# A change to a kernel

A Trainium2 kernel in raw Bass. Each change is traced through the code before it is run; then its result is given, and at the end why.

## The inputs

From the reference program:

~~~python
D_MODEL = 1024
BATCH = 1
SEQ = 256
DEPTH = 2
CHUNK = 64
Q_BLOCK = 128
RMS_EPS = 1e-6
LN_EPS = 1e-5
ROPE_THETA = 500000.0
ROPE_FRACTION = 4
DIFF_HEADS = D_MODEL // 256
DIFF_HEAD_DIM = 64
DIFF_WIDTH = DIFF_HEADS * 2 * DIFF_HEAD_DIM
CONV_CHANNELS = D_MODEL - DIFF_WIDTH
CONV_WIDTH = 31
SSM_CHANNELS = D_MODEL // 4
SSM_GROUP = 16
SSM_GROUPS = SSM_CHANNELS // SSM_GROUP
SSM_STATE = 64
DT_MIN = 1e-3
DT_MAX = 1e-1
MLA_V_DIM = 128
MLA_HEADS = (D_MODEL - SSM_CHANNELS) // MLA_V_DIM
MLA_NOPE_DIM = 128
MLA_ROPE_DIM = 64
MLA_Q_RANK = D_MODEL // 4
MLA_KV_RANK = D_MODEL // 8
MLA_ROPE_THETA = 10000.0
D_FF = -(-8 * D_MODEL // (3 * 256)) * 256
EVEN_IN = 3 * DIFF_WIDTH + 2 * CONV_CHANNELS
ODD_IN = SSM_CHANNELS + MLA_Q_RANK + MLA_KV_RANK + MLA_ROPE_DIM
GRID_W = 64
CTX_LEN = 256
HEAD_DIM = 64
NA_HEADS = 8
NA_WIN_H = 8
NA_WIN_W = 16
GQA_Q_HEADS = 8
GQA_KV_HEADS = 2
GQA_REP = GQA_Q_HEADS // GQA_KV_HEADS
NA_WIDTH = NA_HEADS * HEAD_DIM
EPS = 1e-6
def setup_inputs(seed=0):
    out = dict(first_inputs(seed))
    for name, value in second_inputs(seed + 1).items():
        if name != "x":
            out[name + "_2"] = value
    return out
def setup_inputs(seed=0):
    import zlib
    import numpy as np
    out = dict(_drawn_inputs(seed))
    spreads = {}
    factors = {'l0_mix_post': 2.814,
     'l0_subln': 3.302,
     'l0_conv_ln_g': 3.852,
     'l0_conv_ln_b': 3.678,
     'l0_ffn_pre': 3.1,
     'l0_ffn_post': 4.4,
     'l1_mix_pre': 4.204,
     'l1_mix_post': 5.059,
     'l1_a_re': 8.0,
     'l1_a_im': 2.829,
     'l1_log_dt': 3.027,
     'l1_b_re': 4.218,
     'l1_b_im': 3.778,
     'l1_c_re': 3.853,
     'l1_c_im': 4.103,
     'l1_b_glu': 8.0,
     'l1_q_norm': 8.0,
     'l1_kv_norm': 5.542,
     'l1_ffn_pre': 4.02,
     'l1_ffn_post': 6.093,
     'b_mod_2': 5.56,
     'norm1_2': 8.0,
     'na_rpb_2': 8.0,
     'q_gain_2': 8.0,
     'k_gain_2': 8.0,
     'norm2_2': 5.361,
     'final_norm_2': 2.82}
    for name, (base, spread) in spreads.items():
        noise = np.random.default_rng([zlib.crc32(name.encode()), seed]).standard_normal(out[name].shape)
        drawn = base * np.exp(spread * noise) if base else spread * noise
        out[name] = __import__('jax').numpy.asarray(drawn.astype(out[name].dtype))
    for name, factor in factors.items():
        out[name] = (out[name] * factor).astype(out[name].dtype)
    return out
~~~

## The kernel

This version passes the check below. Parts that the changes do not touch are left out, as marked.

~~~python
from contextlib import ExitStack
import numpy as np
import concourse.bass as bass
from concourse import mybir
F32 = mybir.dt.float32
F32R = mybir.dt.float32r
I32 = mybir.dt.int32
ALU = mybir.AluOpType
ACT = mybir.ActivationFunctionType
AX_X = mybir.AxisListType.X
P = 128
D = 1024
SEQ = 256
TT = SEQ // P
KD = D // P
FF = -(-8 * D // (3 * 256)) * 256
HALF = 1024
RING = 6
GU_W = 256
FF_STEPS = FF // GU_W
GU_CH = KD * 2 * GU_W // HALF
DN_CH = GU_W // P
# ... lines 23 to 26 left out
SSM_C, SSM_T, SSM_J = D // 4, (D // 4) // P, 8
# ... lines 28 to 117 left out
           "w_ffn_in_2", "w_ffn_out_2"]
class Plan:
# ... lines 120 to 125 stand in the diff
        tiles, col, rows = [], 0, w.shape[0] // P
        for n, width in enumerate(widths):
            col = at[n] if at else col
            step = min(rows, {512: 2, 256: 4, 192: 4, 384: 2}[width])
            parts = []
            for k in range(0, rows, step):
                self.source[self.count] = (w, k, step, col, width)
                parts.append((self.count, k, step))
                self.count += 1
            tiles.append((col, width, parts))
            col += width
        self.tiles[name] = tiles
        if counted:
            self.tile_no[name] = self.evacuated
            self.evacuated += len(tiles)
    def ffn(self, name, gate, up, down):
        self.order.append(name)
# ... lines 143 to 148 stand in the diff
def build(nc, a, out):
# ... lines 150 to 163 stand in the diff
        if n == "c1":
            plan.gemm("in_c1", w_in2[l], [512, 512, 256], at=[512, 1024, 2048])
            continue
        plan.gemm(f"in_{n}", w_in2[l], [512] * 4 + [256] + [512] * 4)
# ... lines 168 to 172 left out
    FFNS = [n for n in plan.order if n.startswith("ffn")]
    split_at, n_split = {}, 0
# ... lines 175 to 177 left out
        split_at[n] = n_split
# ... lines 179 to 193 left out
    with ExitStack() as stack:
        def sb(name, shape, dt=F32, st=stack):
            return st.enter_context(nc.sbuf_tensor(name, shape, dt))
        def sem(name):
            return stack.enter_context(nc.semaphore(name))
        raw = sb("raw", [P, RING, HALF])
        wh = sb("wh", [P, RING, HALF], F32R)
        wl = sb("wl", [P, RING, HALF], F32R)
        X = sb("X", [P, TT, D])
        Y = sb("Y", [P, TT, D])
        xh = sb("xh", [P, KD, SEQ], F32R)
        xl = sb("xl", [P, KD, SEQ], F32R)
        xf = sb("xf", [P, 2, 512])
# ... lines 207 to 210 left out
        mod = sb("mod", [P, 2, 4, 12, 2])
        hh = sb("hh", [P, DN_CH, SEQ], F32R)
        hl = sb("hl", [P, DN_CH, SEQ], F32R)
        small = sb("small", [P, 400])
# ... lines 215 to 222 stand in the diff
        def view(phase, *shape, at=None):
            n = int(np.prod(shape))
# ... lines 225 to 251 left out
        sg1, h1 = view("ff1", TT, GU_W), view("ff1", TT, GU_W)
# ... lines 253 to 290 left out
        bank = [stack.enter_context(nc.psum_tensor(f"bank{i}", [P, 512], F32)) for i in range(8)]
        scratch, modbank = bank[6], bank[7]
# ... lines 293 to 296 left out
        def V_(name, k=None):
            s, e = VCOL[name]
            return vec[:, s:e] if k is None else vec[:, s + k:s + k + 1]
        def R_(name):
            return row[:, RCOL[name][0]:RCOL[name][1]]
        ident = C_("ident")
# ... lines 303 to 307 left out
        def words(t):
            return t.bitcast(F32)
# ... lines 310 to 314 left out
        zero, eps6, eps5 = scalars(1), scalars(1), scalars(1)
# ... lines 316 to 322 left out
        nscale, csilu, gcol = scalars(8), scalars(16), scalars(8)
# ... lines 324 to 326 left out
        con_in, vec_in, row_in, b_in, c_in, glu_in = (sem(n) for n in ("con_in", "vec_in", "row_in", "b_in", "c_in", "glu_in"))
        x_in, ctx_in, gain_in, fgain_in, bias_in = (sem(n) for n in ("x_in", "ctx_in", "gain_in", "fgain_in", "bias_in"))
        out_stored = sem("out_stored")
        raw_loaded = [sem(f"raw_loaded{i}") for i in range(RING)]
        hi_ready, lo_ready, chunk_used = sem("hi_ready"), sem("lo_ready"), sem("chunk_used")
        const_set = sem("const_set")
        norm_ss, norm_std, norm_xn = sem("norm_ss"), sem("norm_std"), sem("norm_xn")
        norm_tr, norm_xt, xt_split = sem("norm_tr"), sem("norm_xt"), sem("xt_split")
        evac = sem("evac")
# ... lines 336 to 342 stand in the diff
        qk_tr, qk_ev, sc_done, max_done, exp_done, w_done = (sem(n) for n in ("qk_tr", "qk_ev", "sc_done", "max_done", "exp_done", "w_done"))
        wt_tr, wt_ev, pv_done, o_sq, o_std, o_norm, o_tr = (sem(n) for n in ("wt_tr", "wt_ev", "pv_done", "o_sq", "o_std", "o_norm", "o_tr"))
        u_tr, u_ev, conv_y, conv_mean, conv_sq, conv_var, conv_std, conv_xc, conv_z = (
            sem(n) for n in ("u_tr", "u_ev", "conv_y", "conv_mean", "conv_sq", "conv_var", "conv_std", "conv_xc", "conv_z"))
        lat_ss, lat_std, lat_xn, lat_tr, lat_ev = (sem(n) for n in ("lat_ss", "lat_std", "lat_xn", "lat_tr", "lat_ev"))
        ssm_ut, ssm_uev, mla_rope, mla_tr, mla_ev = (sem(n) for n in ("ssm_ut", "ssm_uev", "mla_rope", "mla_tr", "mla_ev"))
        bu_done, bu_taken, x_state, y_state, y_skip, z_gelu, z_glu, z_sig = (
            sem(n) for n in ("bu_done", "bu_taken", "x_state", "y_state", "y_skip", "z_gelu", "z_glu", "z_sig"))
        at_sc, at_max, at_exp, at_p, at_tr, at_ev, at_pv, at_y = (
            sem(n) for n in ("at_sc", "at_max", "at_exp", "at_p", "at_tr", "at_ev", "at_pv", "at_y"))
# ... lines 353 to 366 left out
        def _(sp):
            sp.dma_start(X[:, 0, :], a["x"][0:P, :]).then_inc(x_in, 16)
            sp.dma_start(X[:, 1, :], a["x"][P:SEQ, :]).then_inc(x_in, 16)
# ... lines 370 to 377 stand in the diff
                dst = raw[:, j % RING, 0:rows * width].rearrange("p (k n) -> p k n", k=rows)
                src = w[k * P:(k + rows) * P, col:col + width].rearrange("(k p) n -> p k n", p=P)
                if rows > 1:
                    h = rows // 2
                    parts = [(dst[:, 0:h], src[:, 0:h]), (dst[:, h:], src[:, h:])]
                else:
                    h = width // 2
                    parts = [(dst[:, :, 0:h], src[:, :, 0:h]), (dst[:, :, h:], src[:, :, h:])]
# ... lines 386 to 393 left out
            def load_down(slot, down, r):
                for at in (0, D // 2):
                    sp.dma_start(raw[:, slot, at:at + D // 2], down[bass.ds(r, P), at:at + D // 2])\
                      .then_inc(raw_loaded[slot], 16)
            def load_ffn(name, between=None):
                j0 = plan.first[name]
                gate, up, down = plan.source[name]
                for c in range(GU_CH):
                    slot_free(j0 + c)
# ... lines 403 to 412 stand in the diff
                            load_down(j % RING, down, i * GU_W + (c - GU_CH) * P)
                for c in range(DN_CH):
                    j = j0 + FF_CH - DN_CH + c
                    slot_free(j)
                    load_down(j % RING, down, FF - GU_W + c * P)
            def load_bias(l):
                sp.wait_ge(xt_split, split_at["m_c0" if l == 0 else "m_x0"] + 4)
                for h in range(NAH):
                    for half, dr in ((0, 5), (1, 4)):
                        at = (l * NAH + h) * RPB_R * RPB_C + dr * RPB_C + RPB_C // 2 - 63
# ... lines 423 to 429 stand in the diff
                    sp.wait_ge(res_done, TT)
                    for i, w in enumerate(("c_re", "c_im")):
                        sp.dma_start(cz[i], a[w].rearrange("p (j c) -> p j c", j=SSM_J)).then_inc(c_in, 16)
# ... lines 433 to 444 left out
            sp.wait_ge(xt_split, n_split)
            sp.dma_start(fgain, a["post"][4:5, :].broadcast_to([P, D])).then_inc(fgain_in, 16)
            for t in range(TT):
                sp.wait_ge(fin, t + 1)
                sp.dma_start(out[t * P:(t + 1) * P, :], Y[:, t, :]).then_inc(out_stored, 16)
            sp.wait_ge(out_stored, 16 * TT)
        def size(j):
            return plan.source[j][2] * plan.source[j][4]
        @block.gpsimd
# ... lines 454 to 460 stand in the diff
                j0 = plan.first[name]
                if name.startswith("ffn"):
# ... lines 463 to 472 stand in the diff
        def _(act):
# ... lines 474 to 479 stand in the diff
                    if j >= RING:
                        act.wait_ge(chunk_used, j - RING + 1)
                    nc.scalar.activation(wh[:, s, 0:n], raw[:, s, 0:n], ACT.Copy).then_inc(hi_ready, 1)
                at[0] = max(at[0], end)
            def ahead(job):
                hi_until(plan.end(job) + RING)
            steps = [0]
            def step(ins):
                steps[0] += 1
                ins.then_inc(act_step, 1)
            def settle():
                act.wait_ge(act_step, steps[0])
            def prepare_roots():
# ... lines 493 to 499 stand in the diff
                    ready(t)
                    if TT * n + t:
                        act.wait_ge(norm_ss, TT * n + t)
                    nc.scalar.activation(xf.rearrange("p a b -> p (a b)"), src[:, t, :], ACT.Square,
                                         accum_out=sumsq[:, t:t + 1]).then_inc(norm_ss, 1)
# ... lines 505 to 510 stand in the diff
                    if pair >= 2:
                        act.wait_ge(xt_split, split_at[name] + pair - 1)
                    for k in (2 * pair, 2 * pair + 1):
                        c = 256 * (k % 2)
                        nc.scalar.activation(xf[:, pair % 2, c:c + 256], banks[pair][:, c:c + 256], ACT.Identity,
                                             scale=scale(k), bias=shift(k)).then_inc(norm_xt, 1)
# ... lines 517 to 550 left out
            def residual_done(name, t):
                act.wait_ge(res_done, TT * res_no[name] + t + 1)
            def ffn(name, sg):
                f, j0 = FFNS.index(name), plan.first[name]
                hi_until(j0 + RING)
                hi_until(j0 + RING + GU_CH)
                def silu():
                    for t in range(TT):
                        nc.scalar.activation(sg[:, t, :], gub[t][:, 0:GU_W], ACT.Silu).then_inc(silu_ready, 1)
                act.wait_ge(chunk_used, j0 + GU_CH)
                silu()
                j1 = j0 + RING + GU_CH
                with act.Fori(0, FF_STEPS - 2) as i:
                    def hi_in_loop(j):
                        s = j % RING
                        act.wait_ge(raw_loaded[s], i * 32 + 32 * (j // RING + 1))
                        act.wait_ge(chunk_used, i * RING + (j - RING + 1))
                        nc.scalar.activation(wh[:, s, :], raw[:, s, :], ACT.Copy).then_inc(hi_ready, 1)
                    for c in range(GU_CH):
                        hi_in_loop(j1 + c)
                    act.wait_ge(chunk_used, i * RING + (j1 + GU_CH - RING))
                    silu()
                    for c in range(GU_CH, RING):
                        hi_in_loop(j1 + c)
                at[0] = j1 + (FF_STEPS - 2) * RING
                hi_until(j0 + FF_CH)
                act.wait_ge(chunk_used, j0 + FF_CH - 2 * DN_CH)
# ... lines 578 to 587 stand in the diff
            nc.scalar.activation(lamp, lamp, ACT.Exp).then_inc(lam_e, 1)
            act.wait_ge(disc_v, 1)
            nc.scalar.activation(mag, t8a, ACT.Exp).then_inc(disc_a, 1)
            nc.scalar.activation(sn, th, ACT.Sin).then_inc(disc_a, 1)
            nc.scalar.activation(hs, th, ACT.Sin, scale=0.5).then_inc(disc_a, 1)
# ... lines 593 to 604 left out
            for b in range(4):
                act.wait_ge(b_tr, b + 1)
                for i in range(2):
                    nc.scalar.activation(bt[i][:, 2 * b:2 * b + 2, :],
                                         scratch[:, 256 * i:256 * i + 256].rearrange("p (a b) -> p a b", a=2),
                                         ACT.Copy).then_inc(b_ev, 1)
            for qb in range(2):
# ... lines 612 to 614 left out
                for i in range(2 * DHEADS):
                    b = (bank[4 + i // per], bank[i // per])[qb]
# ... lines 617 to 636 stand in the diff
            for c in range(CONV_T):
# ... lines 638 to 647 stand in the diff
            nc.scalar.activation(lsd[:, 0:2], lsq[:, 0:2], ACT.Sqrt, scale=1.0 / 256, bias=eps6).then_inc(lat_std, 1)
            nc.scalar.activation(lsd[:, 2:4], lsq[:, 2:4], ACT.Sqrt, scale=1.0 / 128, bias=eps6).then_inc(lat_std, 1)
            act.wait_ge(lat_tr, 1)
            for k in range(3):
                nc.scalar.activation(xf[:, k // 2, 256 * (k % 2):256 * (k % 2) + 256],
                                     bank[k // 2][:, 256 * (k % 2):256 * (k % 2) + 256], ACT.Identity,
                                     scale=V_("q_norm", k) if k < 2 else V_("kv_norm", 0), bias=zero).then_inc(lat_ev, 1)
# ... lines 655 to 657 left out
            for b in range(8):
# ... lines 659 to 666 left out
                else:
                    nc.scalar.activation(qrT[:, 2, :], bank[1][:, 0:256], ACT.Copy).then_inc(mla_ev, 1)
# ... lines 669 to 675 stand in the diff
                    g = u0 + u
# ... lines 677 to 683 left out
                for u in range(n_units):
# ... lines 685 to 691 left out
                    nc.scalar.activation(pT[:, h % 2, 0:n, (u % 2) * P:(u % 2) * P + P],
# ... lines 693 to 699 stand in the diff
            act.wait_ge(z_glu, 1)
            for c in range(SSM_T):
# ... lines 702 to 708 stand in the diff
                return mod[:, l, k % 4, 2 * which + k // 4, s:s + 1]
            def mod_norm(name, s, l, shift, ready):
# ... lines 711 to 766 left out
        def _(dve):
            v = nc.vector
            steps = [0]
            def step(ins):
                steps[0] += 1
                ins.then_inc(dve_step, 1)
            def settle(back=0):
                dve.wait_ge(dve_step, steps[0] - back)
            def split(k, n, src, done):
                h = xh[:, k:k + n, :]
                shaped = src.rearrange("p (a b) -> p a b", a=n)
                step(v.tensor_copy(h, shaped))
                settle()
                v.tensor_tensor(xl[:, k:k + n, :], shaped, words(h), ALU.subtract).then_inc(done, 1)
            def row_norm(name, src):
                n = norm_no[name]
                for t in range(TT):
                    dve.wait_ge(norm_std, TT * n + t + 1)
                    step(v.reciprocal(rstd[:, t:t + 1], std[:, t:t + 1]))
                    settle()
                    v.tensor_scalar(Y[:, t, :], src[:, t, :], rstd[:, t:t + 1], None, ALU.mult).then_inc(norm_xn, 1)
                for pair in range(KD // 2):
                    dve.wait_ge(norm_xt, KD * n + 2 * pair + 2)
                    split(2 * pair, 2, xf[:, pair % 2, :], xt_split)
            def tile_done(name, i):
                dve.wait_ge(chunk_used, plan.tiles[name][i][2][-1][0] + 1)
            def take(name, i, put):
                tile_done(name, i)
                width = plan.tiles[name][i][1]
# ... lines 796 to 831 left out
            def ffn(name, sg, h):
                f = FFNS.index(name)
                def hidden(i):
                    for t in range(TT):
                        dve.wait_ge(silu_ready, i * TT + (f * FF_STEPS * TT + t + 1))
                        v.tensor_tensor(h[:, t, :], sg[:, t, :], gub[t][:, GU_W:], ALU.mult).then_inc(h_ready, 1)
                    dve.wait_ge(hid_tr, i + (f * FF_STEPS + 1))
                    src = scratch[:, :].rearrange("p (a b) -> p a b", a=DN_CH)
                    v.tensor_copy(hh[:, :, :], src).then_inc(hid_split, 1)
                    dve.wait_ge(hid_split, i * 2 + (2 * f * FF_STEPS + 1))
                    v.tensor_tensor(hl[:, :, :], src, words(hh)[:, :, :], ALU.subtract).then_inc(hid_split, 1)
                with dve.Fori(0, FF_STEPS) as i:
                    hidden(i)
            def spread(t, *shape):
                return t.broadcast_to([P, *shape])
            step(v.memset(zero, 0.0))
            step(v.memset(eps6, 1e-6))
# ... lines 849 to 856 stand in the diff
            settle()
            v.engine_nop().then_inc(const_set, 1)
            row_norm("mix0", X)
            dve.wait_ge(row_in, 16)
# ... lines 861 to 870 stand in the diff
            step(v.tensor_tensor(th, li, dt, ALU.mult))
# ... lines 872 to 1031 left out
            v.tensor_tensor(yc, yc, mean, ALU.subtract).then_inc(conv_xc, 1)
# ... lines 1033 to 1038 left out
            v.tensor_tensor(yc, yc, spread(xf[:, 1, 0:SEQ].unsqueeze(1), CONV_T, SEQ), ALU.mult).then_inc(conv_xc, 1)
            for pair in range(2):
# ... lines 1041 to 1048 stand in the diff
                for c in range(4):
# ... lines 1050 to 1058 stand in the diff
            take("in1", 0, lambda t, p: v.tensor_copy(proj[:, t, 0:512], p))
            take("in1", 1, lambda t, p: v.tensor_copy(proj[:, t, 512:704], p))
            dve.wait_ge(evac, plan.tile_no["in1"] + 2)
            parts = [(256, 512), (512, 640)]
# ... lines 1063 to 1131 left out
            for j in range(SSM_J):
# ... lines 1133 to 1159 left out
                v.scalar_tensor_tensor(out=xs[:, j % 2, 1, :], in0=zz[:, 1, SEQ:], scalar=-1.0, in1=zz[:, 0, SEQ:],
                                       op0=ALU.mult, op1=ALU.subtract).then_inc(x_state, 1)
            dve.wait_ge(y_state, SSM_J)
            dve.wait_ge(x_state, 2 * SSM_J)
# ... lines 1164 to 1166 left out
                ins.then_inc(y_skip, 1) if c == SSM_T - 1 else step(ins)
            dve.wait_ge(z_sig, SSM_T)
# ... lines 1169 to 1177 stand in the diff
                return mod[:, l, :, 2 * which:2 * which + 2, s].rearrange("p b a -> p a b")
# ... lines 1179 to 1253 left out
            def half_block(s, l):
# ... lines 1255 to 1257 left out
                tiles = [1, 2, 4] if name == "c1" else range(9)
# ... lines 1259 to 1283 left out
                if s == XS:
                    dve.wait_ge(bias_in, 16 * 2 * NAH * (l + 1))
                    rows = bias.rearrange("p h d u -> p (h d) u")
# ... lines 1287 to 1325 left out
            for t in range(TT):
                v.scalar_tensor_tensor(out=Y[:, t, :], in0=X[:, t, :], scalar=rstd[:, t:t + 1], in1=fgain, op0=ALU.mult,
                                       op1=ALU.mult).then_inc(fin, 1)
        @block.tensor
# ... lines 1330 to 1337 stand in the diff
                return mm(dst, x_hi, w_lo, start=False, stop=last, skip_group_check=True)
            def x_ready(name, pairs=4):
                pe.wait_ge(xt_split, split_at[name] + pairs)
            def column_tile(name, i, shift=0, x_name=None):
# ... lines 1342 to 1344 left out
                _, width, parts = plan.tiles[name][i]
                for j, k0, rows in parts:
# ... lines 1347 to 1350 left out
                    for r in range(rows):
                        k = k0 + r
                        first, last = k == 0, j == parts[-1][0] and r == rows - 1
                        w = slice(r * width, (r + 1) * width)
                        for t in range(TT):
                            x = slice(t * P, t * P + P)
                            ins = product(bank[2 * (q % 3) + t][:, 0:width], xh[:, shift + k, x], xl[:, shift + k, x],
                                          wh[:, s, w], wl[:, s, w], first, last)
                    ins.then_inc(chunk_used, 1)
# ... lines 1360 to 1382 stand in the diff
                    for t in range(TT):
                        ins = tr(b[:, 256 * i + P * t:256 * i + P * t + P], src(i, t), ident)
                ins.then_inc(done, 1)
            def rows_turn(name):
                n = norm_no[name]
# ... lines 1388 to 1402 stand in the diff
                        for r in range(2):
                            k = 2 * c + r
                            w = slice(r * 512, r * 512 + 512)
# ... lines 1406 to 1409 left out
                        ins.then_inc(chunk_used, 1)
# ... lines 1411 to 1414 left out
                    turn(scratch, lambda c, t: h[:, t, c * P:c * P + P], hid_tr)
                def down(j, i=None, step=0, first=False, last=False):
# ... lines 1417 to 1424 stand in the diff
                            for t in range(TT):
                                x = slice(t * P, t * P + P)
                                ins = product(accb[n][t][:, :], hh[:, c, x], hl[:, c, x], wh[:, s, w], wl[:, s, w],
# ... lines 1428 to 1433 stand in the diff
                down(j1 + GU_CH, first=True)
                hidden_turn(step=1)
# ... lines 1436 to 1482 left out
            for b in range(4):
                if b:
                    pe.wait_ge(b_ev, 2 * b)
                turn(scratch, lambda i, t: bbar[i][:, 2 * b + t, :], b_tr)
            pe.wait_ge(qk_ev, 4)
            for qb in range(2):
                n, per = ((P, 4), (SEQ, 2))[qb]
                for i in range(2 * DHEADS):
                    h, c = i % DHEADS, slice(64 * (i // DHEADS), 64 * (i // DHEADS) + 64)
                    b = bank[(4 if qb == 0 else 0) + i // per][:, (i % per) * n:(i % per) * n + n]
                    mm(b, qkT[c, h, qb * P:qb * P + P], qkT[c, DHEADS + h, 0:n], start=True, stop=False,
# ... lines 1494 to 1501 stand in the diff
            ins.then_inc(wt_tr, 1)
            pe.wait_ge(w_done, 2)
# ... lines 1504 to 1510 stand in the diff
                    for kc in range(qb + 1):
                        w = w0T[:, h, :] if qb == 0 else w1T[:, 2 * h + kc, :]
# ... lines 1513 to 1522 stand in the diff
                    x = src[:, c, :] if at == 0 else src[:, c * SEQ:(c + 1) * SEQ]
# ... lines 1524 to 1538 stand in the diff
                    ins = tr(bank[k // 2][:, 256 * (k % 2) + P * t:256 * (k % 2) + P * t + P],
                             proj[:, t, 256 + k * P:256 + k * P + P], ident)
            ins.then_inc(lat_tr, 1)
# ... lines 1542 to 1547 stand in the diff
                    pe.wait_ge(mla_ev, b - 5)
                def src(i, t):
# ... lines 1550 to 1575 left out
            def drive(j):
                if j >= 3:
                    pe.wait_ge(bu_taken, j - 2)
                for i in range(2):
                    ins = mm(bank[j % 3][:, SEQ * i:SEQ * i + SEQ], bt[i][:, j, :], uT1[:, j // 4, :], start=True, stop=True,
                             skip_group_check=True)
                ins.then_inc(bu_done, 1)
# ... lines 1583 to 1589 stand in the diff
                mm(y, cz[1][:, j, :], xs[:, j % 2, 1, :], start=False, stop=j % 4 == 3, skip_group_check=True)\
# ... lines 1591 to 1597 stand in the diff
                for k in range(SSM_T):
# ... lines 1599 to 1611 stand in the diff
                if n % 2:
# ... lines 1613 to 1617 left out
            def half_block(s, l):
# ... lines 1619 to 1625 left out
                for b, (what, half) in enumerate(banks):
                    if b == 6:
                        pe.wait_ge(qt_ev, qt_at[name] + 1)
                    def src(i, t):
# ... lines 1630 to 1694 left out
~~~

## The check

Each version is built for the chip and then run in the instruction-level simulator with its race detector on. The run must end, and the outputs must be finite and agree with the reference within bounds. A version can fail by a data race, a semaphore race, a deadlock, NaN or inf, wrong values, a read of memory that it has not written, or a refusal by the build. The simulator fills memory that was never written with NaN and refuses most reads of bytes that still belong to an earlier tile.

## Change 1, to the kernel above

~~~diff
--- before.py
+++ after.py
@@ -120,6 +120,7 @@
     def __init__(self):
         self.count, self.tiles, self.order, self.first, self.source = 0, {}, [], {}, {}
         self.tile_no, self.evacuated = {}, 0
+        self.whole, self.mod_taken, self.mod_end = [], [0, 0], [0, 0]
     def gemm(self, name, w, widths, counted=True, at=None):
         self.order.append(name)
         self.first[name] = self.count
@@ -143,6 +144,18 @@
         self.first[name] = self.count
         self.source[name] = (gate, up, down)
         self.count += FF_CH
+    def modulation(self, name, l, w, n):
+        self.order.append(name)
+        self.first[name] = self.count
+        for _ in range(n):
+            tile, part = divmod(self.mod_taken[l], KD // 2)
+            self.source[self.count] = (w, 2 * part, 2, 512 * tile, 512)
+            self.whole.append(self.count)
+            self.mod_taken[l] += 1
+            self.count += 1
+        self.mod_end[l] = self.count
+    def split(self, end):
+        return end - sum(j < end for j in self.whole)
     def end(self, name):
         at = self.order.index(name) + 1
         return self.first[self.order[at]] if at < len(self.order) else self.count
@@ -150,14 +163,24 @@
     plan = Plan()
     w_in2, w_mod = a["w_in_2"], a["w_mod_2"]
     plan.gemm("in0", a["l0_w_in"], [512] * 5)
-    plan.gemm("mod0", w_mod[0], [512] * 12, counted=False)
+    for name, n in (("mod0_scores", 4), ("mod0_rows", 4), ("mod0_values", 4), ("mod0_conv", 30)):
+        plan.modulation(name, 0, w_mod[0], n)
     plan.gemm("out0", a["l0_w_out"], [512] * 2)
+    plan.modulation("mod0_norm", 0, w_mod[0], 6)
     plan.ffn("ffn0", a["l0_w_gate"], a["l0_w_up"], a["l0_w_down"])
+    plan.modulation("mod1_in", 1, w_mod[1], 4)
     plan.gemm("in1", a["l1_w_in"], [512, 192])
+    plan.modulation("mod1_lat", 1, w_mod[1], 3)
     plan.gemm("uq", a["l1_w_uq"], [384] * 3)
     plan.gemm("ukv", a["l1_w_ukv"], [512] * 3)
-    plan.gemm("mod1", w_mod[1], [512] * 12, counted=False)
+    plan.modulation("mod1_rope", 1, w_mod[1], 5)
+    for j in range(SSM_J):
+        plan.modulation(f"mod1_ssm{j}", 1, w_mod[1], 2)
+    plan.modulation("mod1_gelu", 1, w_mod[1], 10)
+    plan.modulation("mod1_glu", 1, w_mod[1], 3)
     plan.gemm("out1", a["l1_w_out"], [512] * 2)
+    plan.modulation("mod1_norm", 1, w_mod[1], 7)
+    assert plan.mod_taken == [48, 48]
     plan.ffn("ffn1", a["l1_w_gate"], a["l1_w_up"], a["l1_w_down"])
     for s, l in ((CTX, 0), (XS, 0), (CTX, 1), (XS, 1)):
         n = f"{'cx'[s]}{l}"
@@ -215,8 +238,7 @@
         ones, avg = sb("ones", [P, P]), sb("avg", [P, P])
         arena = sb("arena", [P, ARENA])
         with ExitStack() as first:
-            ch = sb("ch", [P, KD, P + 22], F32R, first)
-            cl = sb("cl", [P, KD, P + 22], F32R, first)
+            cw = sb("cw", [P, KD, P + 22], F32, first)
         extra = sb("extra", [P, TT * D])
         C = extra[:, :].rearrange("p (t d) -> p t d", t=TT)
         used = {}
@@ -336,7 +358,7 @@
         y_half, res_ss, res_sum, res_std, res_done = (sem(n) for n in ("y_half", "res_ss", "res_sum", "res_std", "res_done"))
         silu_ready, h_ready, hid_tr, hid_split = sem("silu_ready"), sem("h_ready"), sem("hid_tr"), sem("hid_split")
         dve_step, act_step = sem("dve_step"), sem("act_step")
-        c_silu, c_split, disc_a, disc_v, b_bar, b_tr, b_ev = (sem(n) for n in ("c_silu", "c_split", "disc_a", "disc_v", "b_bar", "b_tr", "b_ev"))
+        c_silu, c_set, disc_a, disc_v, b_bar, b_tr, b_ev = (sem(n) for n in ("c_silu", "c_set", "disc_a", "disc_v", "b_bar", "b_tr", "b_ev"))
         lam_p, lam_e = sem("lam_p"), sem("lam_e")
         mod_row, mod_tr, mod_ready = sem("mod_row"), sem("mod_tr"), sem("mod_ready")
         glu_sig, glu_done, rope_done = sem("glu_sig"), sem("glu_done"), sem("rope_done")
@@ -370,8 +392,10 @@
             sp.dma_start(con[:, :], a["consts"]).then_inc(con_in, 16)
             sp.dma_start(vec[:, :], a["vecs"]).then_inc(vec_in, 16)
             def slot_free(j):
-                if j >= RING:
-                    sp.wait_ge(lo_ready, j - RING + 1)
+                if j >= RING and j - RING in plan.whole:
+                    sp.wait_ge(chunk_used, j - RING + 1)
+                elif j >= RING:
+                    sp.wait_ge(lo_ready, plan.split(j - RING + 1))
             def load(j):
                 w, k, rows, col, width = plan.source[j]
                 slot_free(j)
@@ -403,10 +427,12 @@
                     load_gu((j0 + c) % RING, gate, up, c, 0)
                 if between:
                     between()
+                if j0 - 1 in plan.whole:
+                    sp.wait_ge(chunk_used, j0)
                 with sp.Fori(0, FF_STEPS - 1) as i:
                     for c in range(GU_CH + DN_CH):
                         j = j0 + GU_CH + c
-                        sp.wait_ge(lo_ready, i * RING + (j - RING + 1))
+                        sp.wait_ge(lo_ready, i * RING + plan.split(j - RING + 1))
                         if c < GU_CH:
                             load_gu(j % RING, gate, up, c, i * GU_W + GU_W)
                         else:
@@ -423,7 +449,7 @@
                         src = bass.AP(a["rpb"].tensor, at, [[1, 64], [RPB_C, 6], [1, 64]])
                         sp.dma_start(bias[64 * half:64 * half + 64, h, :, :], src).then_inc(bias_in, 16)
             def load_ctx():
-                sp.wait_ge(chunk_used, plan.end("mod1"))
+                sp.wait_ge(chunk_used, plan.mod_end[1])
                 sp.dma_start(C[:, :, :], a["ctx"].rearrange("(t p) d -> p t d", p=P)).then_inc(ctx_in, 16)
             for name in plan.order:
                 if name == "in1":
@@ -454,7 +480,7 @@
         def _(pool):
             def lo(j, n):
                 s = j % RING
-                pool.wait_ge(hi_ready, j + 1)
+                pool.wait_ge(hi_ready, plan.split(j + 1))
                 nc.gpsimd.tensor_tensor(wl[:, s, 0:n], raw[:, s, 0:n], words(wh)[:, s, 0:n], ALU.subtract)\
                   .then_inc(lo_ready, 1)
             for name in plan.order:
@@ -463,10 +489,10 @@
                     with pool.Fori(0, FF_STEPS) as i:
                         for c in range(RING):
                             s = (j0 + c) % RING
-                            pool.wait_ge(hi_ready, i * RING + (j0 + c + 1))
+                            pool.wait_ge(hi_ready, i * RING + plan.split(j0 + c + 1))
                             nc.gpsimd.tensor_tensor(wl[:, s, :], raw[:, s, :], words(wh)[:, s, :], ALU.subtract)\
                               .then_inc(lo_ready, 1)
-                else:
+                elif j0 not in plan.whole:
                     for j in range(j0, plan.end(name)):
                         lo(j, size(j))
         @block.scalar
@@ -474,6 +500,8 @@
             at = [0]
             def hi_until(end):
                 for j in range(at[0], min(end, plan.count)):
+                    if j in plan.whole:
+                        continue
                     s = j % RING
                     n = size(j) if j in plan.source else HALF
                     act.wait_ge(raw_loaded[s], 32 * (j // RING + 1))
@@ -493,7 +521,7 @@
                 if steps[0]:
                     settle()
                 step(nc.scalar.activation(spare, eps6, ACT.Sqrt))
-            def row_norm(name, src, scale, shift, ready):
+            def row_norm(name, src, scale, shift, ready, meanwhile=lambda: None):
                 n = norm_no[name]
                 prepare_roots()
                 for t in range(TT):
@@ -505,6 +533,7 @@
                     act.wait_ge(norm_ss, TT * n + t + 1)
                     nc.scalar.activation(std[:, t:t + 1], sumsq[:, t:t + 1], ACT.Sqrt, scale=1.0 / D, bias=eps6)\
                       .then_inc(norm_std, 1)
+                meanwhile()
                 banks = turn_banks(name)
                 for pair in range(KD // 2):
                     act.wait_ge(norm_tr, 4 * n + pair + 1)
@@ -578,10 +607,10 @@
                 silu()
             def tail(name):
                 hi_until(plan.end(name) + RING - 2)
-            hi_until(RING)
             act.wait_ge(const_set, 1)
             act.wait_ge(vec_in, 16)
-            row_norm("mix0", X, lambda k: V_("l0_mix_pre", k), lambda k: zero, lambda t: act.wait_ge(x_in, 16 * TT))
+            row_norm("mix0", X, lambda k: V_("l0_mix_pre", k), lambda k: zero, lambda t: act.wait_ge(x_in, 16 * TT),
+                     lambda: hi_until(2))
             nc.scalar.activation(csilu, V_("c"), ACT.Silu).then_inc(c_silu, 1)
             nc.scalar.activation(dt, V_("log_dt"), ACT.Exp).then_inc(disc_a, 1)
             act.wait_ge(lam_p, 2)
@@ -617,20 +646,19 @@
                     c = (i % per) * n
                     nc.scalar.activation(s[:, 2 * (i % DHEADS) + i // DHEADS, :], b[:, c:c + n], ACT.Exp, bias=mx0[:, 8 * qb + i:8 * qb + i + 1],
                                          accum_out=sm0[:, 8 * qb + i:8 * qb + i + 1]).then_inc(exp_done, 1)
-            m0 = plan.first["mod0"]
-            hi_until(m0 + 8 + RING)
+            ahead("mod0_scores")
             act.wait_ge(wt_tr, 1)
             nc.scalar.activation(w0T, bank[4][:, :].rearrange("p (a b) -> p a b", a=DHEADS), ACT.Copy).then_inc(wt_ev, 1)
             act.wait_ge(wt_tr, 2)
             for b in range(2):
                 nc.scalar.activation(w1T[:, 4 * b:4 * b + 4, :], bank[b][:, :].rearrange("p (a b) -> p a b", a=4),
                                      ACT.Copy).then_inc(wt_ev, 1)
-            hi_until(m0 + 16 + RING)
+            ahead("mod0_rows")
             for qb in range(2):
                 act.wait_ge(o_sq, qb + 1)
                 nc.scalar.activation(osd[:, 4 * qb:4 * qb + 4], osq[:, 4 * qb:4 * qb + 4], ACT.Sqrt, scale=1.0 / (2 * DH),
                                      bias=eps6).then_inc(o_std, 1)
-            hi_until(m0 + 44 + RING)
+            ahead("mod0_conv")
             act.wait_ge(conv_var, 1)
             nc.scalar.activation(xf[:, 0, 0:SEQ], scratch[:, 256:512], ACT.Sqrt, bias=eps5).then_inc(conv_std, 1)
             act.wait_ge(conv_xc, 2)
@@ -638,10 +666,12 @@
                 nc.scalar.activation(yc[:, c, :], yc[:, c, :], ACT.Silu, scale=V_("ln_g", c), bias=V_("ln_b", c))\
                   .then_inc(conv_z, 1)
             post_gemm("out0", 1)
-            row_norm("ffn0", X, lambda k: V_("l0_ffn_pre", k), lambda k: zero, lambda t: residual_done("out0", t))
+            row_norm("ffn0", X, lambda k: V_("l0_ffn_pre", k), lambda k: zero, lambda t: residual_done("out0", t),
+                     lambda: hi_until(plan.first["ffn0"] + 2))
             ffn("ffn0", sg1)
             post_ffn("ffn0", 2)
-            row_norm("mix1", X, lambda k: V_("l1_mix_pre", k), lambda k: zero, lambda t: residual_done("ffn0", t))
+            row_norm("mix1", X, lambda k: V_("l1_mix_pre", k), lambda k: zero, lambda t: residual_done("ffn0", t),
+                     lambda: hi_until(plan.first["in1"] + 2))
             tail("in1")
             act.wait_ge(evac, plan.tile_no["in1"] + 2)
             act.wait_ge(lat_ss, 1)
@@ -669,7 +699,6 @@
                     ins = nc.scalar.activation(krT, bank[1][:, 256:512], ACT.Copy)
                 ins.then_inc(mla_ev, 1)
             act.dma_start(wglu, a["l1_w_glu"].rearrange("(k p) n -> p k n", p=P)).then_inc(glu_in, 16)
-            hi_until(plan.first["mod1"] + RING)
             def softmax(name, n_units, keys, p_ring, p_slots, pT, kcs):
                 u0 = unit_at[name]
                 def exps(u):
@@ -693,7 +722,7 @@
                                          bank[3 + u % 2][:, 0:n * P].rearrange("p (a b) -> p a b", a=n), ACT.Copy)\
                       .then_inc(at_ev, 1)
             softmax("mla", 2 * MH, lambda u: P if u % 2 == 0 else SEQ, p1, 3, pT1, lambda u: 1 + u % 2)
-            hi_until(plan.first["mod1"] + 36 + RING)
+            ahead(f"mod1_ssm{SSM_J - 1}")
             act.wait_ge(y_skip, 1)
             yv, zv = zz[:, 0, :], zz[:, 1, :]
             nc.scalar.activation(zv, yv, ACT.Gelu_apprx_tanh).then_inc(z_gelu, 1)
@@ -702,7 +731,8 @@
                 nc.scalar.activation(yv[:, 256 * c:256 * c + 256], scratch[:, 256 * c:256 * c + 256], ACT.Sigmoid,
                                      bias=V_("b_glu", c)).then_inc(z_sig, 1)
             post_gemm("out1", 3)
-            row_norm("ffn1", X, lambda k: V_("l1_ffn_pre", k), lambda k: zero, lambda t: residual_done("out1", t))
+            row_norm("ffn1", X, lambda k: V_("l1_ffn_pre", k), lambda k: zero, lambda t: residual_done("out1", t),
+                     lambda: hi_until(plan.first["ffn1"] + 2))
             ffn("ffn1", sg1)
             post_ffn("ffn1", None)
             def mod_col(l, which, k, s):
@@ -849,8 +879,7 @@
             step(v.memset(eps5, 1e-5))
             step(v.memset(ones[:, :], 1.0))
             step(v.memset(avg[:, :], 1.0 / CONV_C))
-            step(v.memset(ch[:, :, :].bitcast(F32), 0.0))
-            step(v.memset(cl[:, :, :].bitcast(F32), 0.0))
+            step(v.memset(cw[:, :, :], 0.0))
             step(v.memset(uT[:, :, 0:PAD], 0.0))
             step(v.memset(pc[:, :, 0:1], 1.0))
             step(v.memset(ps_[:, :, 0:1], 0.0))
@@ -861,10 +890,7 @@
             for i, (q, k) in enumerate((("lq1", "lk1"), ("lq2", "lk2"))):
                 v.tensor_tensor_reduce(R_(q), R_(q), R_(k), 1.0, 0.0, ALU.mult, ALU.add, lamp[:, i:i + 1]).then_inc(lam_p, 1)
             dve.wait_ge(c_silu, 1)
-            cs2 = csilu.rearrange("p (k s) -> p k s", s=2)
-            step(v.tensor_copy(ch[:, :, 22:24], cs2))
-            settle()
-            v.tensor_tensor(cl[:, :, 22:24], cs2, words(ch)[:, :, 22:24], ALU.subtract).then_inc(c_split, 1)
+            v.tensor_copy(cw[:, :, 22:24], csilu.rearrange("p (k s) -> p k s", s=2)).then_inc(c_set, 1)
             lr, li = V_("a_re"), V_("a_im")
             dve.wait_ge(disc_a, 1)
             step(v.tensor_tensor(t8a, lr, dt, ALU.mult))
@@ -1041,8 +1067,8 @@
                 dve.wait_ge(conv_z, 2 * pair + 2)
                 split(4 + 2 * pair, 2, yc[:, 2 * pair:2 * pair + 2, :].rearrange("p a b -> p (a b)"), xt_split)
             def modulation(l):
-                rows = Y[0:24, 1, 512:1024]
-                dve.wait_ge(chunk_used, plan.end(f"mod{l}"))
+                rows = xf[0:24, 1, :]
+                dve.wait_ge(chunk_used, plan.mod_end[l])
                 v.tensor_copy(rows, modbank[0:24, :]).then_inc(mod_row, 1)
                 dve.wait_ge(mod_tr, l + 1)
                 bm = V_("b_mod").rearrange("p (l c n) -> p l c n", l=2, c=4)[:, l]
@@ -1050,9 +1076,9 @@
                     src = modbank[:, 24 * c:24 * c + 24].rearrange("p (n s) -> p n s", s=2)
                     v.tensor_tensor(mod[:, l, c], src, spread(bm[:, c].unsqueeze(2), 12, 2), ALU.add).then_inc(mod_ready, 1)
                 dve.wait_ge(mod_ready, 4 * l + 4)
-            modulation(0)
             post_gemm("out0")
             row_norm("ffn0", X)
+            modulation(0)
             ffn("ffn0", sg1, h1)
             post_ffn("ffn0")
             row_norm("mix1", X)
@@ -1169,9 +1195,9 @@
             step(v.tensor_tensor(zz[:, 0, :], zz[:, 0, :], zz[:, 1, :], ALU.mult))
             settle()
             split(0, 2, zz[:, 0, :], xt_split)
-            modulation(1)
             post_gemm("out1")
             row_norm("ffn1", X)
+            modulation(1)
             ffn("ffn1", sg1, h1)
             post_ffn("ffn1")
             def mod_cols(l, which, s):
@@ -1330,8 +1356,8 @@
         def _(pe):
             mm, tr = nc.tensor.matmul, nc.tensor.transpose
             def chunk_ready(j):
-                pe.wait_ge(hi_ready, j + 1)
-                pe.wait_ge(lo_ready, j + 1)
+                pe.wait_ge(hi_ready, plan.split(j + 1))
+                pe.wait_ge(lo_ready, plan.split(j + 1))
             def product(dst, x_hi, x_lo, w_hi, w_lo, first, last):
                 mm(dst, x_hi, w_hi, start=first, stop=False, skip_group_check=True)
                 mm(dst, x_lo, w_hi, start=False, stop=False, skip_group_check=True)
@@ -1360,23 +1386,21 @@
             def gemm(name, shift=0, x_name=None):
                 for i in range(len(plan.tiles[name])):
                     column_tile(name, i, shift, x_name if i == 0 else None)
-            def mod_tiles(l, tiles):
-                for n in tiles:
-                    parts = plan.tiles[f"mod{l}"][n][2]
+            def modulate(name):
+                for j in range(plan.first[name], plan.end(name)):
+                    w, k0, rows, col, width = plan.source[j]
+                    n = col // width
                     c = slice(22 - 2 * n, 22 - 2 * n + P)
-                    for j, k0, rows in parts:
-                        chunk_ready(j)
-                        s = j % RING
-                        for r in range(rows):
-                            k = k0 + r
-                            w = slice(r * 512, r * 512 + 512)
-                            ins = product(modbank[:, :], ch[:, k, c], cl[:, k, c], wh[:, s, w], wl[:, s, w],
-                                          n == 0 and k == 0, n == 11 and k == KD - 1)
-                        ins.then_inc(chunk_used, 1)
+                    pe.wait_ge(raw_loaded[j % RING], 32 * (j // RING + 1))
+                    for r in range(rows):
+                        k = k0 + r
+                        ins = mm(modbank[:, :], cw[:, k, c], raw[:, j % RING, r * width:(r + 1) * width],
+                                 start=n == 0 and k == 0, stop=n == 11 and k == KD - 1, skip_group_check=True)
+                    ins.then_inc(chunk_used, 1)
             def mod_turn(l):
                 pe.wait_ge(mod_row, l + 1)
                 for c in range(4):
-                    ins = tr(modbank[:, 24 * c:24 * c + 24], Y[0:24, 1, 512 + P * c:512 + P * c + P], ident[0:24, 0:24])
+                    ins = tr(modbank[:, 24 * c:24 * c + 24], xf[0:24, 1, P * c:P * c + P], ident[0:24, 0:24])
                 ins.then_inc(mod_tr, 1)
             def turn(b, src, done):
                 for i in range(2):
@@ -1388,15 +1412,15 @@
                 pe.wait_ge(norm_xn, TT * n + TT)
                 for pair in range(KD // 2):
                     turn(turn_banks(name)[pair], lambda i, t: Y[:, t, (2 * pair + i) * P:(2 * pair + i + 1) * P], norm_tr)
-            def ffn(name, h):
+            def ffn(name, h, between=lambda: None):
                 f, j0 = FFNS.index(name), plan.first[name]
                 def gate_up(j, i=None, step=0, x_name=None):
                     more = 0 if i is None else i * RING
                     if f + step:
                         pe.wait_ge(h_ready, (0 if i is None else i * TT) + TT * (f * FF_STEPS + step))
                     for c in range(GU_CH):
-                        pe.wait_ge(hi_ready, more + (j + c + 1))
-                        pe.wait_ge(lo_ready, more + (j + c + 1))
+                        pe.wait_ge(hi_ready, more + plan.split(j + c + 1))
+                        pe.wait_ge(lo_ready, more + plan.split(j + c + 1))
                         if x_name:
                             x_ready(x_name, c + 1)
                         s = (j + c) % RING
@@ -1417,8 +1441,8 @@
                     more = 0 if i is None else i * RING
                     pe.wait_ge(hid_split, (0 if i is None else i * 2) + 2 * (f * FF_STEPS + step + 1))
                     for c in range(DN_CH):
-                        pe.wait_ge(hi_ready, more + (j + c + 1))
-                        pe.wait_ge(lo_ready, more + (j + c + 1))
+                        pe.wait_ge(hi_ready, more + plan.split(j + c + 1))
+                        pe.wait_ge(lo_ready, more + plan.split(j + c + 1))
                         s = (j + c) % RING
                         for n in range(2):
                             w = slice(n * 512, n * 512 + 512)
@@ -1428,6 +1452,7 @@
                                               first and c == 0, last and c == DN_CH - 1)
                         ins.then_inc(chunk_used, 1)
                 gate_up(j0, x_name=name)
+                between()
                 hidden_turn()
                 j1 = j0 + GU_CH
                 gate_up(j1, step=1)
@@ -1494,8 +1519,8 @@
                        skip_group_check=True)
                     ins = mm(b, ident, C_(f"mask{qb}"), start=False, stop=True, skip_group_check=True)
                 ins.then_inc(sc_done, 1)
-            pe.wait_ge(c_split, 1)
-            mod_tiles(0, range(2))
+            pe.wait_ge(c_set, 1)
+            modulate("mod0_scores")
             pe.wait_ge(w_done, 1)
             for h in range(DHEADS):
                 ins = tr(bank[4][:, h * P:h * P + P], s0[:, 2 * h, :], ident)
@@ -1504,7 +1529,7 @@
             for i in range(2 * DHEADS):
                 ins = tr(bank[i // 4][:, (i % 4) * P:(i % 4) * P + P], s1[:, 2 * (i // 2), (i % 2) * P:(i % 2) * P + P], ident)
             ins.then_inc(wt_tr, 1)
-            mod_tiles(0, range(2, 4))
+            modulate("mod0_rows")
             for qb in range(2):
                 pe.wait_ge(wt_ev, (1, 3)[qb])
                 for h in range(DHEADS):
@@ -1513,10 +1538,11 @@
                         ins = mm(bank[2 + qb][:, h * P:h * P + P], w, v0[:, kc, h * P:h * P + P], start=kc == 0,
                                  stop=kc == qb, skip_group_check=True)
                 ins.then_inc(pv_done, 1)
+            modulate("mod0_values")
             pe.wait_ge(o_norm, 2)
             for b in range(2):
                 turn(bank[4 + b], lambda i, t: o0[:, t, (2 * b + i) * P:(2 * b + i + 1) * P], o_tr)
-            mod_tiles(0, range(4, 11))
+            modulate("mod0_conv")
             for at, src, ready, done in ((0, yc, conv_y, conv_mean), (SEQ, s1.rearrange("p a b -> p (a b)"), conv_sq, conv_var)):
                 pe.wait_ge(ready, 1)
                 for c in range(CONV_T):
@@ -1524,15 +1550,17 @@
                     ins = mm(scratch[:, at:at + SEQ], avg[:, :], x, start=c == 0, stop=c == CONV_T - 1,
                              skip_group_check=True)
                 ins.then_inc(done, 1)
-            mod_tiles(0, range(11, 12))
             gemm("out0", x_name="out0")
-            mod_turn(0)
+            modulate("mod0_norm")
             rows_turn("ffn0")
-            ffn("ffn0", h1)
+            ffn("ffn0", h1, lambda: mod_turn(0))
+            pe.wait_ge(mod_ready, 4)
+            modulate("mod1_in")
             rows_turn("mix1")
             gemm("in1", x_name="mix1")
             pe.wait_ge(evac, plan.tile_no["in1"] + 2)
             turn(scratch, lambda i, t: proj[:, t, i * P:i * P + P], ssm_ut)
+            modulate("mod1_lat")
             pe.wait_ge(lat_xn, 2 * TT)
             for k in range(3):
                 for t in range(TT):
@@ -1542,6 +1570,7 @@
             x_ready("lat1", 2)
             gemm("uq")
             gemm("ukv", shift=2)
+            modulate("mod1_rope")
             pe.wait_ge(mla_rope, 1)
             for b in range(8):
                 if b >= 6:
@@ -1583,7 +1612,7 @@
             for j in range(3):
                 drive(j)
             for j in range(SSM_J):
-                mod_tiles(1, [j])
+                modulate(f"mod1_ssm{j}")
                 pe.wait_ge(x_state, 2 * j + 2)
                 y = scratch[:, SEQ * (j // 4):SEQ * (j // 4) + SEQ]
                 mm(y, cz[0][:, j, :], xs[:, j % 2, 0, :], start=j % 4 == 0, stop=False, skip_group_check=True)
@@ -1591,7 +1620,7 @@
                   .then_inc(y_state, 1)
                 if j + 3 < SSM_J:
                     drive(j + 3)
-            mod_tiles(1, range(SSM_J, 10))
+            modulate("mod1_gelu")
             pe.wait_ge(z_gelu, 1)
             pe.wait_ge(glu_in, 16)
             for o in range(SSM_T):
@@ -1599,13 +1628,13 @@
                     ins = mm(scratch[:, SEQ * o:SEQ * o + SEQ], wglu[:, k, o * P:o * P + P], zz[:, 1, SEQ * k:SEQ * k + SEQ],
                              start=k == 0, stop=k == SSM_T - 1, skip_group_check=True)
             ins.then_inc(z_glu, 1)
-            mod_tiles(1, range(10, 12))
+            modulate("mod1_glu")
             x_ready("out1", 1)
             pe.wait_ge(at_y, MH)
             gemm("out1")
-            mod_turn(1)
+            modulate("mod1_norm")
             rows_turn("ffn1")
-            ffn("ffn1", h1)
+            ffn("ffn1", h1, lambda: mod_turn(1))
             def gate_rows(name):
                 n = gate_no[name]
                 pe.wait_ge(diag_set, n + 1)
~~~

### Trace

1. The diff, hunk by hunk.
- `Plan`: adds `whole`, `mod_taken`, `mod_end`, `modulation()` and `split()`.
- `build`: the 48 chunks of each `w_mod[l]` are spread over named jobs.
- SBUF: `ch`, `cl` (F32R) become `cw` (F32); `c_split` becomes `c_set`.
- SP: `slot_free`, an added `chunk_used` wait before the ffn loop, `load_ctx`.
- Pool: `split` counts; whole jobs are skipped.
- ACT: `hi_until` skips whole chunks; `meanwhile` in `row_norm`; `ahead(...)`; two `hi_until` calls removed.
- DVE: `cw` memset and copy; `rows` moves to `xf[0:24, 1, :]`; `modulation(l)` moves after `row_norm("ffn<l>")`.
- PE: `split` counts; `modulate` reads `raw`; `mod_turn` runs inside `ffn`; a `mod_ready` wait.

2. Chunk numbers. RING=6, GU_CH=4, DN_CH=2, FF_STEPS=11, so `FF_CH`=66. Ranges: in0 0-19; mod0_scores 20-23, rows 24-27, values 28-31, conv 32-61; out0 62-69; mod0_norm 70-75; ffn0 76-141; mod1_in 142-145; in1 146-151; mod1_lat 152-154. The sums 4+4+4+30+6 and 4+3+5+16+10+3+7 are both 48, so the assert holds. mod1_norm has 7 chunks just before ffn1. `split(63)`=21, `split(77)`=29; no whole chunk lies inside an ffn, so `i * RING + split(...)` stays linear.

3. Does PE consume chunks in plan order, as `chunk_used` counting needs? PE runs scores, rows, values, conv, out0, mod0_norm, ffn0, mod1_in, in1, mod1_lat, uq, ukv, rope, ssm0-7, gelu, glu, out1, mod1_norm, ffn1. This equals `plan.order`, with one increment per chunk. The Trainium skill, "PSUM — Partial Sum Buffer", states that matmuls start and complete in program order, so the count names the chunk.

4. Reuse of `raw` slots. `slot_free(26)` finds 20 whole and waits `chunk_used` 21, the increment of PE's last read of chunk 20. `slot_free(20)` waits `lo_ready` `split(15)`=15. ffn0 prologue: j=76..79 wait `chunk_used` 71..74. Loop trip 0: j=80 reuses the slot of chunk 74 and j=81 that of 75; both are whole, and `lo_ready` `split(75)`=28 says nothing of them. The added `sp.wait_ge(chunk_used, j0)` waits for 76, which covers both. j=82 waits `split(77)`=29, Pool's read of chunk 76. For ffn1 the same line covers chunks j0-2 and j0-1. Loads 142-147 follow ffn chunks and wait `lo_ready` `split(137)` onward. Each slot has its reader awaited.

5. `raw_loaded`. `modulate` waits `32 * (j // RING + 1)`, two half DMAs of 16 per load. The next load of the slot waits on PE's use of this one, so no other increment can meet the value. The `then_inc` lines of `load` are left out.

6. `wh`/`wl` reuse. ACT at j=62 waits `chunk_used` 57, which implies chunk 14, the last split user of slot 2, is consumed. Pool's previous write and read of that slot precede PE's use through `chunk_ready`. Nothing stays open here.

7. Can ACT's look-ahead block what PE needs?
- `ahead("mod0_scores")` and `ahead("mod0_rows")` reach 30 and 34, all whole past 19.
- `ahead("mod0_conv")` reaches 68: j=67 needs `chunk_used` 62, which `modulate("mod0_conv")` gives. That follows `o_norm`, whose `o_std` ACT has already issued. `conv_var` comes after on both engines.
- `meanwhile` for ffn0 copies 76, 77 and needs `chunk_used` 71, 72. `modulate("mod0_norm")` precedes `rows_turn("ffn0")` and waits only for loads, which wait for out0's `lo_ready`.
- ffn0 start: `hi_until(82)` needs `chunk_used` up to 76; `hi_until(86)` needs 77..80 from the first `gate_up`, which precedes `between()`.
- mix1: j=146, 147 need 141, 142, the end of ffn0.
- `tail("in1")` reaches 156: j=155 needs `chunk_used` 150, inside in1. Its load waits `lo_ready` of chunk 149.
- uq and ukv loads behind chunks 152-154 need `modulate("mod1_lat")`, which follows `evac` and the `ssm_ut` turn and precedes `lat_xn`.
- `ahead("mod1_ssm7")` spans gelu's first 6 chunks and copies nothing new.
The bodies of ACT's `post_gemm`, `post_ffn` and the uq/ukv calls are left out. The printed waits form no cycle.

8. The removed `hi_until(RING)`. It carried only `raw_loaded` waits for chunks 0-5. `hi_until(2)` now runs after `norm_std` is signalled; PE's `rows_turn` needs no weight chunk. The call that copies chunks 2-19 stands in the left-out lines; `hi_until` resumes from `at[0]`=2. The removed `hi_until(first["mod1"] + RING)` carried waits only for its own copies, and rope chunks follow ukv as whole chunks.

9. `cw`. The memset is covered by `settle()` before `const_set`. The copy into columns 22:24 follows `c_silu`, and PE waits `c_set`. For n=0, `c`=22:150, the full 150 columns; for n=11, 0:128. Tile n lands on partitions 2n, 2n+1, with zeros added elsewhere. Both operands are F32 in SBUF, output 512 fp32 in one bank; `mm(scratch, avg, x)` already has plain F32 operands on both sides. `raw[..., r*512:(r+1)*512]` holds row block `k0 + r` by the `(k p) n -> p k n` load.

10. Accumulation in `modbank`. `start` is set at n=0, k=0 only and `stop` at n=11, k=7, which is chunk 75. The group now stays open through out0, `rows_turn`, and for l=1 through mix1, in1, uq, ukv and the MLA turns. A `start` elsewhere in `bank[7]` would clear its bits. Every printed use in that span is banks 0-5 or `scratch`; `column_tile` uses `bank[2 * (q % 3) + t]`. `turn_banks` and the MLA turn banks are left out.

11. DVE `modulation(0)` writes `xf[0:24, 1, :]`. Earlier accesses are ACT's Identity writes for pair 3, awaited by `dve.wait_ge(norm_xt, ...)`, and DVE's own reads in `split`. The copy in `split` is settled. The final `tensor_tensor` reads `xf[:, 1, :]`, increments `xt_split`, and is not awaited by DVE. Does anything sit between it and the write? `dve.wait_ge(chunk_used, 76)` was met before `rows_turn`, so it orders nothing. This is a write after a read on one engine. The same PSUM page states the VectorE queue is strict FIFO, yet that is issue order; "VectorE: DVE Perf Modes" measures stale data for read after write and describes back-to-back Vector ops that are not held. Here the write takes PSUM input after an SBUF-only op and targets columns 0:512 on partitions 0-23, all of them read by the prior op. No semaphore orders the pair.

12. How does the kernel treat that pattern elsewhere? In `hidden`, `hh` is rewritten only after `hid_tr`, behind PE chains. In `split`, each call writes different `xh` rows. In the earlier version `rows` was `Y[0:24, 1, 512:1024]`, for l=0 last read by PE. The unordered write onto `xf` is therefore new with this change, and it occurs on every run, for l=0 and again l=1.

13. The rest of the handshake. PE `mod_turn` waits `mod_row`, then transposes into `modbank`; DVE waits `mod_tr` and then `mod_ready` 4. PE's `pe.wait_ge(mod_ready, 4)` precedes the l=1 `start`. ACT's later writes to `xf` follow the ffn results, hence PE's read. `mod_turn` sits before `hidden_turn`, and DVE's `modulation` before `hidden(0)`, so the order matches on both sides.

14. Weighing. Counts, slot reuse and look-ahead close on printed lines. The one open pair is step 11: the `tensor_tensor` reading `xf[:, 1, :]` and the next DVE instruction writing `xf[0:24, 1, :]`, with only an already met wait between. It is present on every schedule and ranks above the bank 7 question, which no printed line supports. If the detector accepts a same-engine write after read, the version passes. The forecast is a data race on `xf` at `modulation(0)`.

Verdict before the run: it fails with a data race (chance of passing: 42 in 100).

### Result

The version failed with a data race.

~~~text
RaceCondition: Single-core race (core 0)
WRITE(xf) without proper synchronization with prior op READ(xf) which is DVE instruction #371, but this WRITE is only synchronized with DVE instructions through #370.
Prior Instruction I-4988 : DVE TensorTensor wait:S[dve_step]>=316 out=[dt.float32r@xl_set+1536:[[2048, 128], [1, 512]]] in=[dt.float32@xf_set+512:[[1024, 128], [1, 512]], dt.float32@xh_set+1536:[[2048, 128], [1, 512]]] op=AluOpType.subtract  update:S[xt_split]++1
Current Instruction I-4990 : DVE TensorCopy wait:S[chunk_used]>=76 out=[dt.float32@xf_set+512:[[1024, 24], [1, 512]]] in=[dt.float32@bank7_set:[[512, 24], [1, 512]]]  update:S[mod_row]++1
~~~

## Trying a fix

Steps 11 and 12 found it. Prior I-4988 is the last `split` subtract, reading `xf[:, 1, :]` and raising `xt_split`; current I-4990 is the copy into `rows`, waiting only `chunk_used` >= 76. DVE must wait for its own `xt_split` count, for both layers.

~~~diff
--- before.py
+++ after.py
@@ -1069,4 +1069,5 @@
             def modulation(l):
                 rows = xf[0:24, 1, :]
+                dve.wait_ge(xt_split, split_at[f"ffn{l}"] + 4)
                 dve.wait_ge(chunk_used, plan.mod_end[l])
                 v.tensor_copy(rows, modbank[0:24, :]).then_inc(mod_row, 1)
~~~

The wait counts all four pairs of `row_norm("ffn<l>")`, the same total that `x_ready` uses, so the read of `xf` completes before `rows` is written. All four increments precede the wait on DVE, so it cannot block. It covers `modulation(1)` too. The remaining risk is a second fault hidden behind this one, such as a left-out bank list that touches `bank[7]` while layer 1's group is open. Chance of passing: 82 in 100.

The patched version passed the check.

The run confirms that the added wait clears the report; the patched version was not run on a chip. It cures the fault by ordering the write behind the very instruction that reads `xf`, and the change stays whole. Some of the lines that fill `split_at` are left out; the wait takes its count as the printed `x_ready` does. The layer 1 call takes the same line; no run tested it alone.

## Why change 1 failed

The rule comes from the message: a VectorE write onto bytes that an earlier VectorE instruction read, by an instruction that does not itself read them, as here, needs a wait or an explicit drain covering that read; queue order is not accepted. Before the change `rows` was `Y[0:24, 1, 512:1024]`, filled before `post_gemm("out0")`; the `split` subtract just in front of that write took `yc` as its source, not `Y`. The change puts the write onto `xf` directly behind the subtract that reads `xf`. Harm on a chip is unsettled.

The trace in hindsight. Step 11 decided it, naming both instructions and the spent wait of 76. The result settles step 14's doubt: the detector refuses this same-engine write after read, where no wait covers the read. The patched version differs only by one wait, so the printed counts and the bank 7 question caused no failure in the simulator.

Step 2, "`i * RING + split(...)` stays linear": not for SP's `lo_ready` wait at c=0, which looks back to whole chunk 74. At i=1 it waits for 6 + 28 = 34, while chunk 80 needs `split(81)` = 33. It waits one chunk longer than needed, and the patched version keeps that line.

Step 7, "uq and ukv loads behind chunks 152-154 need `modulate("mod1_lat")`": loads 155-157, where uq begins, wait `lo_ready` of chunks 149-151; only loads 158-160 reuse the slots of 152-154.

Step 9, "22:150, the full 150 columns": the slice holds 128 of the 150.

Step 10, "open through out0, `rows_turn`": for l=0 the group stops at chunk 75, before `rows_turn("ffn0")`.

Step 12, "each call writes different `xh` rows": that holds only within one norm; each later `row_norm` calls `split` on the same rows again.

Steps 2 (`FF_CH`=66), 5, 7, 8, 10, step 12's "last read by PE" and step 13's "follow the ffn results" rested on left-out lines, so step 14's "close on printed lines" says too much. The l=1 race of step 12 follows from the code; the failing run stopped before it.

To carry over. When a raw Bass change moves a write onto a scratch buffer or to a new place in its engine's stream, find the earlier readers of those bytes, those on the same engine included, and check that a wait, or for those on the same engine an explicit drain, covers each one's completion, the wait by its own increment or by a later one that is ordered after it. A wait whose count was reached before the reader ran does not order the write after that read.
